# A change to a kernel

A Trainium2 kernel in Tile for eight cores. Each change is traced through the code before it is run; then its result is given, and at the end why.

## The inputs

From the reference program:

~~~python
D_MODEL = 1024
BATCH = 1
SEQ = 512
DEPTH = 1
HEAD_DIM = 64
N_HEADS_FOX = 8
N_HEADS_DSA = 8
N_IDX_HEADS = 8
IDX_DIM = 64
TOPK_MAX = 256
Q_BLOCK = 128
N_BUCKETS = 32
MAX_DISTANCE = 128
D_FF = 2816
EPS = 1e-6
NEG_INF = -1e30
FOX_W = N_HEADS_FOX * HEAD_DIM
DSA_W = N_HEADS_DSA * HEAD_DIM
IDX_Q_W = N_IDX_HEADS * IDX_DIM
IN_SPLITS = (FOX_W, FOX_W, FOX_W, N_HEADS_FOX,
             DSA_W, HEAD_DIM, HEAD_DIM,
             IDX_Q_W, IDX_DIM, N_IDX_HEADS,
             D_MODEL, D_MODEL)
IN_WIDTH = 3 * FOX_W + N_HEADS_FOX + DSA_W + 2 * HEAD_DIM + IDX_Q_W + IDX_DIM + N_IDX_HEADS + 2 * D_MODEL
kernel_name = "hybrid_fox_dsa_macaron_gated"
_drawn_inputs = setup_float32
def setup_float32(seed: int = 0) -> dict:
    key = jax.random.key(0)
    ks = jax.random.split(key, 24)
    f32 = jnp.float32
    def dense(k, fan_in, fan_out):
        return jax.random.normal(k, (fan_in, fan_out), f32) * fan_in ** -0.5
    def gain(k, n):
        return 1.0 + 0.02 * jax.random.normal(k, (n,), f32)
    return {
        "x": jax.random.normal(ks[0], (BATCH, SEQ, D_MODEL), f32),
        "ffn1_norm": gain(ks[1], D_MODEL),
        "ffn1_w_gate": dense(ks[2], D_MODEL, D_FF),
        "ffn1_w_up": dense(ks[3], D_MODEL, D_FF),
        "ffn1_w_down": dense(ks[4], D_FF, D_MODEL),
        "mix_norm": gain(ks[5], D_MODEL),
        "w_in": dense(ks[6], D_MODEL, IN_WIDTH),
        "b_forget": 1.0 + 0.1 * jax.random.normal(ks[7], (N_HEADS_FOX,), f32),
        "fox_q_norm": gain(ks[8], HEAD_DIM),
        "fox_k_norm": gain(ks[9], HEAD_DIM),
        "dsa_q_norm": gain(ks[10], HEAD_DIM),
        "dsa_k_norm": gain(ks[11], HEAD_DIM),
        "rel_bias": 0.5 * jax.random.normal(ks[12], (N_BUCKETS, N_HEADS_DSA), f32),
        "w_branch_a": dense(ks[13], FOX_W, D_MODEL),
        "w_branch_b": dense(ks[14], DSA_W, D_MODEL),
        "w_out": dense(ks[15], D_MODEL, D_MODEL),
        "ffn2_norm": gain(ks[16], D_MODEL),
        "ffn2_w_gate": dense(ks[17], D_MODEL, D_FF),
        "ffn2_w_up": dense(ks[18], D_MODEL, D_FF),
        "ffn2_w_down": dense(ks[19], D_FF, D_MODEL),
    }
def setup_float32(seed=0):
    import zlib
    import numpy as np
    out = dict(_drawn_inputs(seed))
    spreads = {}
    factors = {'ffn1_norm': 4.753,
     'mix_norm': 4.041,
     'b_forget': 4.808,
     'fox_q_norm': 8.0,
     'fox_k_norm': 8.0,
     'dsa_q_norm': 8.0,
     'dsa_k_norm': 8.0,
     'ffn2_norm': 7.522,
     'rel_bias': 3.072}
    for name, (base, spread) in spreads.items():
        noise = np.random.default_rng([zlib.crc32(name.encode()), seed]).standard_normal(out[name].shape)
        drawn = base * np.exp(spread * noise) if base else spread * noise
        out[name] = __import__('jax').numpy.asarray(drawn.astype(out[name].dtype))
    for name, factor in factors.items():
        out[name] = (out[name] * factor).astype(out[name].dtype)
    return out
def setup_inputs():
    return {k: jnp.asarray(v).astype(jnp.bfloat16) for k, v in setup_float32(0).items()}
~~~

## The kernel

This version passes the check below. Parts that the changes do not touch are left out, as marked.

~~~python
import math
from contextlib import ExitStack
import numpy as np
import ml_dtypes
from concourse import mybir
import concourse.bass as bass
dt = mybir.dt
A = mybir.AluOpType
AF = mybir.ActivationFunctionType
X = mybir.AxisListType.X
F32, F16, BF, FR = dt.float32, dt.float16, dt.bfloat16, dt.float32r
GROUPS = [list(range(8))]
AX = ("core_a", "core_b", "hbm")
EPS = 1e-6
WARM = 6
ET = mybir.EngineType
KO = (0, 2, 4, 6, 1, 3, 5, 7)
MT = [(0, 128), (128, 128), (256, 96)]
NEG = -1e30
def input_shard_spec():
    s = {}
    for n in ("ffn1", "ffn2"):
        s[n + "_w_gate"] = (None, AX)
        s[n + "_w_up"] = (None, AX)
        s[n + "_w_down"] = (AX, None)
    return s
def _bucket(rel):
    relf = np.maximum(rel, 1).astype(np.float32)
    large = 16 + (np.log(relf / np.float32(16)) / np.float32(math.log(8.0)) * np.float32(16)).astype(np.int32)
    large = np.minimum(large, 31)
    return np.where(rel < 16, rel, large)
# ... lines 32 to 70 left out
class Arena:
    def __init__(self, pool, limit):
        self.pool, self.limit, self.placed = pool, limit, []
    def __call__(self, name, shape, dtype, s, e):
        n = int(np.prod(shape[1:])) * {F32: 4, FR: 4, F16: 2, BF: 2}[dtype]
        n = (n + 31) // 32 * 32
        busy = sorted((o, o + m) for o, m, a, b in self.placed if not (b < s or e < a))
        off = 0
        for lo, hi in busy:
            if off + n <= lo:
                break
            off = max(off, hi)
        assert off + n <= self.limit, (name, off, n)
        self.placed.append((off, n, s, e))
        return self.pool.tile(list(shape), dtype, name=name, offset=off)
def kernel(tc, ins, outs):
    nc = tc.nc
    with tc.sbuf_pool(name="sb", bufs=1) as sb, tc.psum_pool(name="ps", bufs=1) as pp:
        _body(tc, nc, ins, outs, sb, pp)
def _body(tc, nc, ins, outs, sb, pp):
    V, S, G, T = nc.vector, nc.scalar, nc.gpsimd, nc.tensor
    al = Arena(sb, 206 * 1024)
    seq = [0]
    def bank(i):
        seq[0] += 1
        return pp.tile([128, 512], F32, name=f"bk{seq[0]}", tag=f"b{i}")
    def mm(o, l, r, start, stop):
        T.matmul(o, l, r, start=start, stop=stop, skip_group_check=True)
    d = {k: v[tuple([slice(None)] * len(v.shape))] for k, v in ins.items()}
    c_id, c_oh, c_bf, c_fm, c_im = _consts(nc)
    xr = d["x"][0]
    w_idx = al("w_idx", [128, 8, 712], BF, 0, 4)
    w_mid = al("w_mid", [128, 8, 2056], BF, 0, 4)
    w_gat = [al(f"w_gat{i}", [128, 8, 1024], BF, 2, 4) for i in range(2)]
    idt = al("idt", [128, 128], BF, 0, 9)
# ... lines 106 to 114 left out
    x_sb = [al(f"x_sb{t}", [128, 1024], BF, 0, 0) for t in range(4)]
    wg = al("wg", [128, 8, 352], BF, 0, 0)
    wu = al("wu", [128, 8, 352], BF, 0, 0)
    wd = al("wd", [128, 3, 1024], BF, 0, 1)
# ... lines 119 to 121 left out
    flip = cb[:, 1024:1152]
    identf, onesf, swapf, meanf, two_i = (cf[:, i * 128:(i + 1) * 128] for i in range(5))
    G.memset(onesf, 1.0)
    G.memset(meanf, 1.0 / 1024)
    S.preload_act_table_set("exp_and_others")
    nc.scalar.dma_start(out=idt[:], in_=c_id[:, :])
    ng1 = al("ng1", [8, 128], BF, 0, 0)
    ng2 = al("ng2", [20, 128], BF, 0, 0)
    nc.scalar.dma_start(out=ng1[:], in_=d["ffn1_norm"].rearrange("(k p) -> k p", p=128))
    xv = xr.rearrange("(t p) d -> p t d", p=128)
    for t in range(4):
        nc.sync.dma_start(out=x_sb[t][:], in_=xv[:, t, :])
    nc.sync.dma_start(out=wg[:], in_=d["ffn1_w_gate"].rearrange("(k p) f -> p k f", p=128))
    nc.sync.dma_start(out=wu[:], in_=d["ffn1_w_up"].rearrange("(k p) f -> p k f", p=128))
    bfb = al("bfb", [8, 1], BF, 0, 9)
    rb = al("rb", [64, 8], BF, 0, 0)
    G.memset(rb[:], 1.0)
    for i, n in enumerate(("mix_norm", "ffn2_norm")):
        G.dma_start(out=ng2[i * 8:(i + 1) * 8, :], in_=d[n].rearrange("(k p) -> k p", p=128))
    for i, n in enumerate(("fox_q_norm", "fox_k_norm", "dsa_q_norm", "dsa_k_norm")):
        G.dma_start(out=ng2[16 + i:17 + i, :].rearrange("o (a b) -> o a b", a=2),
                    in_=d[n].unsqueeze(0).unsqueeze(0).to_broadcast([1, 2, 64]))
    G.dma_start(out=bfb[:], in_=d["b_forget"].unsqueeze(1))
    G.dma_start(out=rb[0:32, :], in_=d["rel_bias"])
    pid = nc.sync.partition_id()
    xo = al("xo", [64, 1024], BF, 0, 1)
    nc.sync.dma_start(out=oht[:], in_=c_oh[:, bass.ds(448 - pid * 64, 576)])
    nc.sync.dma_start(out=xo[:], in_=xr[bass.ds(pid * 64, 64), :])
    for mt, (o, m) in enumerate(MT):
        nc.sync.dma_start(out=wd[0:m, mt, :], in_=d["ffn1_w_down"][o:o + m, :])
    wv = d["w_in"].rearrange("(k p) f -> p k f", p=128)
    nc.sync.dma_start(out=cb[:], in_=c_bf[:, :])
    nc.sync.dma_start(out=w_idx[:], in_=wv[:, :, 2056:2768])
    nc.sync.dma_start(out=imask[:], in_=c_im[bass.ds(pid, 1), :, :].rearrange("o p k -> (o p) k"))
    nc.sync.dma_start(out=fmask[:], in_=c_fm[bass.ds(pid, 1), :, :].rearrange("o p k -> (o p) k"))
    wa = al("wa", [128, 4, 1024], BF, 2, 6)
    wb = al("wb", [128, 4, 1024], BF, 2, 6)
    bt0 = al("bt0", [128, 4, 512], BF, 0, 1)
# ... lines 160 to 166 left out
    with tc.manual_schedule(engines={ET.PE}):
# ... lines 168 to 171 left out
        for i in range(9):
            mm(b[:], zw[:, 0:128], zw, True, True)
        wikd = al("wikd", [128, 8, 128], BF, 0, 2)
        wdkd = al("wdkd", [128, 8, 128], BF, 0, 3)
# ... lines 176 to 178 left out
        for hf in range(2):
            G.tensor_copy(wikd[:, :, hf * 64:hf * 64 + 64], w_idx[:, :, 640:704])
            G.tensor_copy(wdkd[:, :, hf * 64:hf * 64 + 64], w_idx[:, :, 0:64])
        V.tensor_copy(identf, ident)
        for h in range(2):
            G.tensor_copy(swapf[:, h * 64:h * 64 + 64], ident[:, 64 - h * 64:128 - h * 64])
        G.tensor_scalar(out=two_i, in0=ident, scalar1=2.0, scalar2=None, op0=A.mult)
        b = bank(7)
        mm(b[:, 0:8], ng1[:], ident[0:8, 0:8], True, True)
        V.tensor_copy(gcol[:, 0:8], b[:, 0:8])
        hi = [al(f"hi{k}", [128, 512], FR, 0, 0) for k in range(8)]
# ... lines 190 to 198 left out
        def sumsq(t):
            V.tensor_tensor_reduce(out=sq_j2[:], in0=x_sb[t][:], in1=x_sb[t][:], scale=1.0, scalar=0.0, op0=A.mult, op1=A.add,
                                   accum_out=ss[:, t:t + 1])
# ... lines 202 to 205 left out
        for i in range(4):
            seq[0] += 1
            pts.append(pp.tile([128, 1024], BF, name=f"pt{i}", tag=f"b{3 + i}"))
# ... lines 209 to 221 left out
        V.tensor_scalar(out=ms4, in0=ss, scalar1=1.0 / 1024, scalar2=EPS, op0=A.mult, op1=A.add)
        G.tensor_tensor(out=rs4, in0=ms4, in1=mhalf, op=A.pow)
# ... lines 224 to 259 left out
        def ep1(mt, m, pg, pu):
            i = mt % 2
            g, t_, c = tg[i][0:m, :], tt[i][0:m, :], tcn[i][0:m, :]
            V.tensor_tensor(out=g, in0=pg[0:m, :], in1=R1f[0:m, :], op=A.mult)
            tanhs.append(S.activation(out=t_, in_=g, func=AF.Tanh, scale=0.5))
            V.tensor_tensor(out=c, in0=pu[0:m, :], in1=R1f[0:m, :], op=A.mult)
            V.tensor_tensor(out=c, in0=c, in1=g, op=A.mult)
            V.scalar_tensor_tensor(out=ah[mt][0:m, :], in0=t_, scalar=1.0, in1=c, op0=A.add, op1=A.mult)
        gb = [[bank(i) for i in ((0, 1), (2, 7))[mt]] for mt in range(2)]
        def part(mts, w):
            for k in KO:
                for mt in mts:
                    o, m = MT[mt]
                    mm(gb[mt][w][0:m, :], wr[w][:, k, o:o + m], hi[k][:], k == KO[0], k == KO[7])
# ... lines 274 to 285 left out
    tscr = nc.dram_tensor("tscr", [8, 576], BF)
    with tc.manual_schedule(engines={ET.SP}):
        nc.sync.dma_start(out=tscr[:, :], in_=tsb[:])
        nc.sync.dma_start(out=w_mid[:, :, 512:1024], in_=wv[:, :, 512:1024])
        for h in range(8):
            src = tscr[h:h + 1, 0:512]
            src = bass.AP(src.tensor, src.offset, [[1, 64], [1, 512]])
            nc.sync.dma_start(out=bt0[(h % 2) * 64:(h % 2) * 64 + 64, h // 2, :], in_=src)
        nc.sync.dma_start(out=w_mid[:, :, 1536:2056], in_=wv[:, :, 1536:2056])
    qbdF = al("qbdF", [128, 4, 128], F16, 1, 5)
    qbdD = al("qbdD", [128, 4, 128], F16, 1, 5)
    G.memset(qbdF[:], 0.0)
    G.memset(qbdD[:], 0.0)
    Q = [al(f"Q{i}", [128, 8, 128 if i < 3 else 64], F32, 0, 1) for i in range(5)]
    IKA = al("IKA", [128, 8, 128], F16, 0, 4)
    KA = al("KA", [128, 8, 320], F16, 0, 5)
    VA = al("VA", [128, 4, 576], F16, 0, 5)
    CUM = al("CUM", [40, 8, 64], BF, 0, 5)
    P = [al(f"P{i}", [128, 8, 128 if i < 3 else 64], F32, 1, 1) for i in range(5)]
    x1T = al("x1T", [128, 8, 64], F32, 1, 6)
    xg = al("xg", [128, 8, 64], F32, 1, 2)
    xh = al("xh", [128, 8, 64], F16, 1, 4)
    xl = al("xl", [128, 8, 64], F16, 1, 2)
    sq = al("sq", [128, 8, 64], F32, 1, 2)
    with tc.collective(replica_groups=GROUPS, shared_outs=[t[:] for t in Q] + [IKA[:], KA[:], VA[:], CUM[:]], sems=9) as cc:
        def xch(i, o, src, **kw):
            n = cc.remote_dma_broadcast_einops(o, src, remote_sem=cc.sems[i], **kw)
            cc.wait_inc(cc.sems[i], n, acquire=[o])
        def fin(ct, b):
            n = ct // 2 if ct < 6 else ct - 3
            o = P[n][:].rearrange("p s (c t) -> p s c t", c=2)[:, :, ct % 2, :] if ct < 6 else P[n][:]
            (V.tensor_copy if ct % 2 else S.copy)(o, b[:].rearrange("p (s t) -> p s t", s=8))
            if ct % 2 or ct == 6:
                xch(n, Q[n][:], P[n][:], rearrange="R p S f -> S p R f")
        def down(ct, b, mts):
            for mt in mts:
                m = MT[mt][1]
                mm(b[:], wdr[0:m, mt, ct * 128:(ct + 1) * 128], ah[mt][0:m, :], mt == 0, mt == 2)
        with tc.manual_schedule(engines={ET.PE}):
            bs = [bank(i) for i in (0, 1, 2, 7, 5, 6, 3, 4)]
            for ct in range(6):
# ... lines 327 to 337 left out
        def late(after, *loads):
            for t, _, _ in loads:
                G.tensor_copy(t, after)
            for _, o, i in loads:
                nc.sync.dma_start(out=o, in_=i)
        wo_v = d["w_out"].rearrange("(k p) f -> p k f", p=128)
        def late_v():
            S.copy(w_gat[0][0:1, 0, 512:513], vx[0:1, 0:1])
            loads = [(w_gat[0][:, :, 512:1024], wv[:, :, 3280:3792]),
                     (w_gat[1][:], wv[:, :, 3792:4816]), (wo[:], wo_v),
                     (wb[:], d["w_branch_b"].rearrange("(k p) f -> p k f", p=128)),
                     (wg2[:], d["ffn2_w_gate"].rearrange("(k p) f -> p k f", p=128)),
                     (wu2[:], d["ffn2_w_up"].rearrange("(k p) f -> p k f", p=128))]
            for o, i in loads:
                nc.sync.dma_start(out=o, in_=i)
        def middle():
            bI, bM, bK = bank(0), bank(4), bank(1)
            for t in (w_mid[0:1, 0, 0:1], wa[0:1, 0, 0:1]):
                V.tensor_copy(t, P[4][0:1, 0, 0:1])
            nc.sync.dma_start(out=w_mid[:, :, 0:512], in_=wv[:, :, 0:512])
            nc.sync.dma_start(out=wa[:], in_=d["w_branch_a"].rearrange("(k p) f -> p k f", p=128))
            CH = ((0, 2), (2, 4), (4, 6), (6, 7), (7, 8))
            fl = lambda t, ch: t[:, CH[ch][0]:CH[ch][1], :].rearrange("p c t -> p (c t)")
            def red(ch):
                V.tensor_reduce(out=fl(xg, ch), in_=Q[ch][:].rearrange("p r f -> p f r"), axis=X, op=A.add)
            def resid(ch, src=None):
                V.scalar_tensor_tensor(out=fl(x1T, ch), in0=fl(xg, ch) if src is None else src, scalar=0.25, in1=fl(xoT, ch),
                                       op0=A.mult, op1=A.add)
            def gain(ch):
                cs = slice(*CH[ch])
                V.tensor_tensor(out=xg[:, cs, :], in0=x1T[:, cs, :],
                                in1=gcol[:, 8:16][:, cs].unsqueeze(2).to_broadcast([128, CH[ch][1] - CH[ch][0], 64]), op=A.mult)
            def high(ch, eng):
                (V.tensor_copy if eng is V else S.copy)(fl(xh, ch), fl(xg, ch))
            def low(ch):
                V.tensor_tensor(out=fl(xl, ch), in0=fl(xg, ch), in1=fl(xh, ch), op=A.subtract)
            def square(ch):
                S.activation(out=fl(sq, ch), in_=fl(x1T, ch), func=AF.Square)
            def keys(ch):
                ks = range(*CH[ch])
                for pi, h in enumerate((xh, xl)):
                    for k in ks:
                        mm(bK[:, 0:64], wikd[:, k, :], h[:, k, :], k == first and pi == 0, k == 7 and pi == 1)
                    if pi == 0:
                        for k in ks:
                            mm(bM[:, 0:64], meanf, sq[:, k, :], k == first, k == 7)
            def queries(ch):
                ks = range(*CH[ch])
                for pi, h in enumerate((xh, xl)):
                    for k in ks:
                        for j in range(4):
                            mm(bI[:, j * 64:(j + 1) * 64], w_idx[:, k, 128 + j * 128:256 + j * 128], h[:, k, :],
                               k == first and pi == 0 and j == 0, k == 7 and pi == 1)
                        mm(bI[:, 320:384], wiwd[:, k, :], h[:, k, :], False, k == 7 and pi == 1)
            first = 2
            for j in range(4):
                b = bank((2, 7, 5, 6)[j])
                mm(b[:], flip, bt0[:, j, :], True, True)
                S.copy(btile[:, j, :], b[:])
            bR = bank(3)
            for r in range(8):
                mm(bR[:, 0:128], identf, Q[0][:, r, :], r == 0, r == 7)
            red(1)
            resid(1)
            gain(1)
            high(1, S)
            square(1)
            resid(0, bR[:, 0:128])
            gain(0)
            high(0, S)
            square(0)
            low(1)
            red(2)
            low(0)
            resid(2)
            gain(2)
            high(2, S)
            square(2)
            red(3)
            low(2)
            resid(3)
            gain(3)
            high(3, S)
            square(3)
            red(4)
            low(3)
            resid(4)
            square(4)
            gain(4)
            high(4, V)
            low(4)
            keys(1)
            queries(1)
            keys(0)
            queries(0)
            keys(2)
            keys(3)
            keys(4)
            queries(2)
            queries(3)
            queries(4)
            S.activation(out=lnr[:], in_=bM[:, 0:64], func=AF.Ln, bias=epsc)
            S.activation(out=R1[:], in_=lnr[:], func=AF.Exp, scale=-0.5)
            V.tensor_scalar(out=epr[:], in0=bM[:, 0:64], scalar1=EPS, scalar2=8 * EPS, op0=A.add, op1=A.mult)
            V.tensor_tensor(out=ikf[:], in0=bK[:, 0:64], in1=R1[:], op=A.mult)
            V.tensor_copy(ikx[:, 0:64], ikf[:])
            V.tensor_tensor(out=ikx[:, 64:128], in0=ikf[:], in1=ikx[:, 0:64], op=A.subtract)
            xch(5, IKA[:], ikx[:], repeat="R p f -> S p R f")
            V.tensor_copy(w_mid[0:1, 0, 1024:1025], ikx[0:1, 64:65])
            V.tensor_copy(w_gat[0][0:1, 0, 0:1], ikx[0:1, 64:65])
            nc.sync.dma_start(out=w_mid[:, :, 1024:1536], in_=wv[:, :, 1024:1536])
            nc.sync.dma_start(out=w_gat[0][:, :, 0:512], in_=wv[:, :, 2768:3280])
            S.copy(iqh[:], bI[:, 0:256])
            V.tensor_copy(iwr[:], bI[0:8, 320:384].unsqueeze(1).to_broadcast([8, 2, 64]))
            V.tensor_tensor(out=iql[:], in0=bI[:, 0:256], in1=iqh[:], op=A.subtract)
            bW, bKK, bQ, bV = bank(6), bank(2), bank(5), bank(3)
            for k in range(8):
                mm(bW[0:8, 64:128], w_mid[:, k, 1536:1544], xh[:, k, :], k == 0, k == 7)
            for k in range(8):
                mm(bKK[:, 256:320], wdkd[:, k, :], xh[:, k, :], k == 0, k == 7)
            mm(bW[:, 448:456], iwr[:].rearrange("p a t -> p (a t)"), identf[0:8, 0:8], True, True)
            mm(bW[0:64, 200:201], R1[0:1, :], onesf[0:1, 0:1], True, True)
            for j in range(4):
                for k in range(8):
                    mm(bKK[:, j * 64:(j + 1) * 64], w_mid[:, k, 512 + j * 128:640 + j * 128], xh[:, k, :], k == 0, k == 7)
            V.tensor_copy(bfc, bfb[:])
            V.tensor_tensor(out=zf[:], in0=bW[0:8, 64:128], in1=R1[0:8, :], op=A.mult)
            V.tensor_copy(wq[:], bW[:, 448:456])
            V.tensor_copy(R1c, bW[0:64, 200:201])
            V.tensor_scalar(out=zf[:], in0=zf[:], scalar1=bfc, scalar2=None, op0=A.add)
            V.scalar_tensor_tensor(out=za[:], in0=zf[:], scalar=-1.0, in1=zf[:], op0=A.mult, op1=A.max)
            S.activation(out=za[:], in_=za[:], func=AF.Exp, scale=-1.0)
            S.activation(out=za[:], in_=za[:], func=AF.Ln, bias=1.0)
            V.tensor_scalar(out=ghalf, in0=gcol[:, 16:24], scalar1=0.5, scalar2=None, op0=A.mult)
            V.scalar_tensor_tensor(out=lf[:], in0=zf[:], scalar=0.0, in1=za[:], op0=A.min, op1=A.subtract)
            V.tensor_tensor_scan(out=lcl[:], data0=onesf[0:8, 0:64], data1=lf[:], initial=0.0, op0=A.mult, op1=A.subtract)
            V.tensor_copy(cl[0:8, :], lcl[:])
            V.tensor_tensor(out=cl[32:40, :], in0=lcl[:], in1=cl[0:8, :], op=A.subtract)
            xch(8, CUM[:], cl[:], repeat="R p f -> S p R f")
            S.activation(out=dsq[:], in_=bKK[:, 0:320], func=AF.Square)
            V.tensor_tensor(out=xn[:], in0=xh[:], in1=R1[:].unsqueeze(1).to_broadcast([128, 8, 64]), op=A.mult)
            ikv = IKA[:].rearrange("p (a b) f -> p a b f", b=2)
            for g in range(2):
                bb = (bank(6), bank(7)) if g == 0 else (bank(0), bank(1))
                for jj in range(2):
                    j = 2 * g + jj
                    for pi, (qq, c) in enumerate(((iqh, 0), (iql, 0), (iqh, 1))):
                        for s in range(2):
                            for r in range(2):
                                rr = slice(r * 64, r * 64 + 64)
                                mm(bb[r][s * 64:s * 64 + 64, jj * 256:jj * 256 + 256].rearrange("p (a t) -> p a t", a=4),
                                   qq[rr, j * 64:(j + 1) * 64], ikv[rr, :, s, c * 64:(c + 1) * 64], pi == 0, pi == 2)
                for r in range(2):
                    S.activation(out=rl[2 * g + r][:], in_=bb[r][:], func=AF.Relu)
            b7k = bank(4)
            e8 = lambda n: epr[:].unsqueeze(1).to_broadcast([128, n, 64])
            mm(b7k[:, 0:320].rearrange("p (a t) -> p a t", t=64), ones_b, e8(5), True, False)
            mm(b7k[:, 0:320], blk, dsq[:], False, True)
            S.activation(out=rd[:], in_=b7k[:, 0:320], func=AF.Ln)
            S.activation(out=rd[:], in_=rd[:], func=AF.Exp, scale=-0.5)
            heads = [(g, r, jj) for g in range(2) for jj in range(2) for r in range(2)]
            for n, (g, r, jj) in enumerate(heads):
                h = 2 * (2 * g + jj) + r
                src = rl[2 * g + r][:, jj * 256:jj * 256 + 256]
                w = wq[:, h:h + 1]
                if n == 1:
                    V.tensor_scalar(out=wk[:], in0=src, scalar1=w, scalar2=None, op0=A.mult)
                else:
                    o = (acc, wk)[n % 2]
                    V.scalar_tensor_tensor(out=o[:], in0=src, scalar=w, in1=imask[:] if n == 0 else o[:],
                                           op0=A.mult, op1=A.add)
                if n == 6:
                    V.tensor_tensor(out=kx[:], in0=bKK[:, 0:320], in1=rd[:], op=A.mult)
                    xch(6, KA[:], kx[:], repeat="R p f -> S p R f")
            V.tensor_tensor(out=acc[:], in0=acc[:], in1=wk[:], op=A.add)
            def topk(r):
                src = acc if r == 0 else wk
                V.max(srt[:, r * 8:r * 8 + 8], src[:])
                if r < 15:
                    V.match_replace(out=wk[:], in_to_replace=srt[:, r * 8:r * 8 + 8], in_values=src[:], imm_value=-3e38)
            for k in range(8):
                mm(bV[0:64, :], xh[:, k, :], w_mid[:, k, 1024:1536], k == 0, k == 7)
            bDv = bank(4)
            for k in range(8):
                mm(bDv[0:64, 128:192], xh[:, k, :], w_idx[:, k, 64:128], k == 0, k == 7)
            S.activation(out=vx[:, 0:512], in_=bV[0:64, :], func=AF.Copy, scale=R1c)
            S.activation(out=vx[:, 512:576], in_=bDv[0:64, 128:192], func=AF.Copy, scale=R1c)
            late_v()
            xch(7, VA[:], vx[:], repeat="R (s i) f -> S (R i) s f", sizes=dict(s=4))
            for c0, w0 in ((0, 0), (256, 1544)):
                for j in range(4):
                    for k in range(8):
                        mm(bQ[:, c0 + j * 64:c0 + j * 64 + 64], w_mid[:, k, w0 + j * 128:w0 + j * 128 + 128], xh[:, k, :], k == 0, k == 7)
            S.activation(out=qsq[:], in_=bQ[:], func=AF.Square)
            b7q = bank(6)
            mm(b7q[:].rearrange("p (a t) -> p a t", t=64), ones_b, e8(8), True, False)
            mm(b7q[:], blk, qsq[:], False, True)
            for gi in range(2):
                c = slice(gi * 256, gi * 256 + 256)
                S.activation(out=tq[:, c], in_=bQ[:, c], func=AF.Copy, scale=qkg[:, gi:gi + 1])
            S.activation(out=rq[:], in_=b7q[:], func=AF.Ln)
            S.activation(out=rq[:], in_=rq[:], func=AF.Exp, scale=-0.5)
            S.preload_act_table_set("exp_and_others")
            topk(0)
            topk(1)
            V.tensor_tensor_scan(out=off[:, 1:9], data0=onesf[0:40, 0:8], data1=CUM[:, :, 63], initial=0.0, op0=A.mult, op1=A.add)
            V.tensor_copy(offb[0:40, :], off[:, 0:8])
            V.tensor_tensor(out=offb[64:104, :], in0=off[:, 0:8], in1=offb[0:40, :], op=A.subtract)
            def gate(i, b, cts):
                for ct in cts:
                    for k in range(8):
                        mm(b[:, ct * 64:(ct + 1) * 64], w_gat[i][:, k, ct * 128:(ct + 1) * 128], xn[:, k, :], k == 0, k == 7)
            def gate_tanh(i, b):
                S.activation(out=eg[i][:], in_=b[:], func=AF.Tanh, scale=0.5)
            st = {}
            SB = (7, 0, 4, 5, 7, 0, 4, 5)
            TB = (6, 3, 6, 3, 7, 0, 4, 5)
            def cums(n):
                b = st[n] = bank(SB[n])
                mm(b[:], sel[0:40, n * 128:(n + 1) * 128], CUM[:].rearrange("p r t -> p (r t)"), True, False)
                mm(b[:].rearrange("p (r t) -> p r t", r=8), sel[0:104, n * 128:(n + 1) * 128],
                   offb[:].unsqueeze(2).to_broadcast([104, 8, 64]), False, False)
            def scores(n):
                kd, j = n // 4, n % 4
                if kd:
                    st[n] = bank(SB[n])
                qb = qbdF if kd == 0 else qbdD
                kk = KA[:, :, j * 64:(j + 1) * 64] if kd == 0 else KA[:, :, 256:320]
                mm(st[n][:].rearrange("p (r t) -> p r t", r=8), qb[:, j, :], kk, kd == 1, kd == 0)
            def choose(n):
                for s, dp in enumerate((dup0, dup1)):
                    mm(st[n][:].rearrange("p (a b t) -> p a b t", b=2, t=64)[:, :, s, :], dp,
                       msel[:].rearrange("p (a t) -> p a t", a=4), False, s == 1)
            def top(n):
                kd, j, i = n // 4, n % 4, n % 4
                V.tensor_tensor_reduce(out=L[i][:], in0=st[n][:], in1=fmask[:] if kd == 0 else btile[:, j, :], scale=-1.0,
                                       scalar=3e38, op0=A.add, op1=A.min, accum_out=stt[:, n, 0:1])
                S.activation(out=Pm[i][:].rearrange("p (s r i) -> p r s i", s=4, r=8),
                             in_=L[i][:].rearrange("p (r s i) -> p r s i", s=4, r=8), func=AF.Exp,
                             scale=-1.0, bias=stt[:, n, 0:1], accum_out=stt[:, n, 1:2])
            def diag(n, eng):
                V.reciprocal(out=stt[:, n, 1:2], in_=stt[:, n, 1:2])
                eng.tensor_scalar(out=dgs[n % 4][:], in0=identf, scalar1=stt[:, n, 1:2], scalar2=None, op0=A.mult)
            def trans(n):
                i = n % 4
                b = st[n, "t"] = bank(TB[n])
                for s in range(4):
                    mm(b[:, s * 128:(s + 1) * 128], Pm[i][:, s * 128:(s + 1) * 128], dgs[i][:], True, True)
            def ptev(n, eng):
                (V.tensor_copy if eng is V else S.copy)(PT[n % 4][:], st[n, "t"][:])
            def pvm(n, bo):
                kd, j, i = n // 4, n % 4, n % 4
                for hf in range(2):
                    c0 = (2 * j + hf) * 64 if kd == 0 else 512
                    for s in range(4):
                        mm(bo[hf * 64:hf * 64 + 64, j * 64:(j + 1) * 64], VA[:, s, c0:c0 + 64],
                           PT[i][:, s * 128 + hf * 64:s * 128 + hf * 64 + 64], s == 0, s == 3)
            def branch(i, b, w, cts):
                for ct in cts:
                    for k in range(4):
                        mm(b[:, ct * 64:(ct + 1) * 64], w[:, k, ct * 128:(ct + 1) * 128], oTs[i][:, k * 64:(k + 1) * 64], k == 0, k == 3)
            def qput(gi, o):
                for hf in range(2):
                    h = slice(hf * 64, hf * 64 + 64)
                    c = slice(gi * 256, gi * 256 + 256)
                    V.tensor_tensor(out=o[h, :, hf * 64:hf * 64 + 64], in0=tq[h, c].rearrange("p (a t) -> p a t", t=64),
                                    in1=rq[h, c].rearrange("p (a t) -> p a t", t=64), op=A.mult)
            for n in range(4):
                cums(n)
            topk(2)
            topk(3)
            topk(4)
            qput(0, qbdF)
            for n in range(4):
                scores(n)
            topk(5)
            qput(1, qbdD)
            bg = bank(1)
            gate(0, bg, range(0, 4))
            top(0)
            topk(6)
            top(1)
            diag(0, G)
            topk(7)
            top(2)
            diag(1, G)
            bo = bank(2)
            trans(0)
            ptev(0, S)
            gate(0, bg, range(4, 6))
            topk(8)
            top(3)
            diag(2, G)
            trans(1)
            ptev(1, S)
            pvm(0, bo)
            gate(0, bg, range(6, 8))
            topk(9)
            diag(3, G)
            trans(2)
            ptev(2, S)
            pvm(1, bo)
            gate_tanh(0, bg)
            trans(3)
            ptev(3, S)
            pvm(2, bo)
            pvm(3, bo)
            S.copy(oTs[0][:], bo[:, 0:256])
            for n in range(4, 8):
                scores(n)
            bg = bank(6)
            gate(1, bg, range(0, 4))
            b = bank(3)
            branch(0, b, wa, range(8))
            S.copy(brs[:], b[:])
            G.tensor_tensor(out=eg[0][:], in0=eg[0][:], in1=brs[:], op=A.mult)
            G.tensor_tensor(out=mg[0][:].rearrange("p a t -> p (a t)"), in0=eg[0][:], in1=brs[:], op=A.add)
            for r in range(10, 16):
                topk(r)
            bS = bank(1)
            mm(bS[:, 0:128], swapf, srt[:], True, True)
            V.tensor_tensor(out=mrg[:], in0=srt[:], in1=bS[:, 127::-1], op=A.max)
            V.tensor_reduce(out=thr, in_=mrg[:], axis=X, op=A.min)
            V.tensor_scalar(out=msel[:], in0=acc[:], scalar1=thr, scalar2=NEG, op0=A.is_lt, op1=A.mult)
            for n in range(4, 8):
                choose(n)
            bO[:] = [bank(1), bank(2)]
            for hf in range(2):
                mm(bO[hf][:, 0:256], two_i, x1T[:, 4 * hf:4 * hf + 4, :].rearrange("p a t -> p (a t)"), True, False)
            bo = bank(3)
            def recip(n):
                V.reciprocal(out=stt[:, n, 1:2], in_=stt[:, n, 1:2])
            def dscale(n):
                V.tensor_scalar(out=dgs[n % 4][:], in0=identf, scalar1=stt[:, n, 1:2], scalar2=None, op0=A.mult)
            top(4)
            top(5)
            top(6)
            recip(4)
            top(7)
            dscale(4)
            recip(5)
            recip(6)
            dscale(5)
            dscale(6)
            recip(7)
            trans(4)
            gate(1, bg, range(4, 6))
            dscale(7)
            trans(5)
            gate(1, bg, range(6, 8))
            ptev(4, V)
            ptev(5, S)
            trans(6)
            ptev(6, S)
            trans(7)
            ptev(7, V)
            gate_tanh(1, bg)
            pvm(5, bo)
            pvm(4, bo)
            pvm(6, bo)
            pvm(7, bo)
            S.copy(oTs[1][:], bo[:, 0:256])
            S.preload_act_table_set("natural_log_exp_and_others")
            b = bank(7)
            for hf in range(2):
                branch(1, b, wb, range(4 * hf, 4 * hf + 4))
                c = slice(hf * 256, hf * 256 + 256)
                m0, m1 = (t[:].rearrange("p a t -> p (a t)")[:, c] for t in mg)
                V.scalar_tensor_tensor(out=eg[1][:, c], in0=eg[1][:, c], scalar=1.0, in1=b[:, c], op0=A.add, op1=A.mult)
                V.tensor_tensor(out=m1, in0=eg[1][:, c], in1=m0, op=A.add)
                b = bank(0)
        bO = []
        def out_proj(i, hf, ks):
            for c in range(4):
                ct = 4 * hf + c
                for k in ks:
                    mm(bO[hf][:, c * 64:(c + 1) * 64], wo[:, k, ct * 128:(ct + 1) * 128], mg[i][:, k, :], False, k == 7)
        lnr = al("lnr", [128, 64], F32, 2, 2)
        R1 = al("R1", [128, 64], F32, 2, 5)
        epr = al("epr", [128, 64], BF, 2, 3)
        ikf = al("ikf", [128, 64], F32, 2, 2)
# ... lines 719 to 721 left out
        iwr = al("iwr", [8, 2, 64], F32, 2, 4)
        wq = al("wq", [128, 8], F32, 2, 4)
        xn = al("xn", [128, 8, 64], F16, 2, 5)
        zf = al("zf", [8, 64], F32, 3, 3)
        za = al("za", [8, 64], F32, 3, 3)
        lf = al("lf", [8, 64], F32, 3, 4)
        bfc = small[0:8, 21:22]
        R1c = small[0:64, 20:21]
        thr = small[:, 22:23]
        ghalf = small[:, 24:32]
        acc = al("acc", [128, 256], F32, 3, 4)
        wk = al("wk", [128, 256], F32, 3, 4)
        srt = al("srt", [128, 128], F32, 3, 4)
        mrg = al("mrg", [128, 128], F32, 3, 4)
        msel = al("msel", [128, 256], BF, 3, 5)
        rl = [al(f"rl{i}", [128, 512], F32, 3, 4) for i in range(4)]
        tq, brs = rl[0], rl[1]
        qsq = al("qsq", [128, 512], BF, 3, 3)
        dsq = al("dsq", [128, 320], BF, 3, 3)
        kx = al("kx", [128, 320], F16, 3, 4)
        vx = al("vx", [64, 576], F16, 3, 4)
        rq = al("rq", [128, 512], F32, 3, 4)
        rd = al("rd", [128, 320], F32, 3, 5)
        lcl = al("lcl", [8, 64], F32, 3, 4)
        eg = [al(f"eg{i}", [128, 512], F32, 3, 6) for i in range(2)]
        mg = [al(f"mg{i}", [128, 8, 64], F16, 4, 6) for i in range(2)]
        L = [al(f"L{i}", [128, 512], F32, 4, 5) for i in range(4)]
        Pm = [al(f"Pm{i}", [128, 512], F16, 4, 5) for i in range(4)]
        PT = [al(f"PT{i}", [128, 512], F16, 4, 5) for i in range(4)]
# ... lines 751 to 757 left out
    HA = [al(f"HA{i}", [128, 8, 256], F16, 5, 7) for i in range(2)]
# ... lines 759 to 761 left out
    OU = [al(f"OU{i}", [128, 8, 128], BF, 5, 8) for i in range(4)]
# ... lines 763 to 767 left out
    with tc.collective(replica_groups=GROUPS, shared_outs=[t[:] for t in HA + [R2A, X2N] + Q2 + OU], sems=12) as cc:
        def xch(i, o, src, **kw):
            n = cc.remote_dma_broadcast_einops(o, src, remote_sem=cc.sems[i], **kw)
            cc.wait_inc(cc.sems[i], n, acquire=[o])
# ... lines 772 to 776 left out
        for hf in range(2):
# ... lines 778 to 792 left out
        S.activation(out=R2o[:], in_=b[:, 0:64], func=AF.Ln, bias=epsc)
# ... lines 794 to 797 left out
        for hf in range(2):
# ... lines 799 to 811 left out
        def ep2(mt, m, pg, pu):
            i = mt % 2
            g, t_, c = ug[i][0:m, :], ut[i][0:m, :], uc[i][0:m, :]
            V.tensor_tensor(out=g, in0=pg[0:m, :], in1=R2f[0:m, :], op=A.mult)
            S.activation(out=t_, in_=g, func=AF.Tanh, scale=0.5)
            V.tensor_tensor(out=c, in0=pu[0:m, :], in1=g, op=A.mult)
            V.scalar_tensor_tensor(out=a2[mt][0:m, :], in0=t_, scalar=1.0, in1=c, op0=A.add, op1=A.mult)
        gu = {mt: [bank(i) for i in ((0, 1), (2, 7), (3, 4))[mt]] for mt in range(3)}
        rtok = small[:, 48:52]
        def gu_mm(mt, ks, inner):
            o, m = MT[mt]
            order = [(k, w) for k in ks for w in range(2)] if inner else [(k, w) for w in range(2) for k in ks]
            for k, w in order:
                mm(gu[mt][w][0:m, :], (wg2, wu2)[w][:, k, o:o + m], hv[k // 4][:, k % 4], k == 0, k == 7)
# ... lines 826 to 840 left out
        def down2(s, mts):
            if s not in banks:
                p = ((5, 6), (0, 1), (2, 7), (3, 4))[s]
                banks[s] = (bank(p[0]), bank(p[1]))
            for mt in mts:
                m = MT[mt][1]
                lh = a2[mt][0:m, s * 128:(s + 1) * 128]
                for hf in range(2):
                    mm(banks[s][hf][:], lh, wd2[0:m, mt, hf * 512:(hf + 1) * 512], mt == 0, mt == 2)
        def send(s):
            V.tensor_scalar(out=P2[s][:, 0:512], in0=banks[s][0][:], scalar1=rtok[:, s:s + 1], scalar2=None, op0=A.mult)
            S.activation(out=P2[s][:, 512:1024], in_=banks[s][1][:], func=AF.Copy, scale=rtok[:, s:s + 1])
            xch(3 + s, Q2[s][:], P2[s][:].rearrange("p (S c) -> p S c", S=8), rearrange="R p S c -> S p R c")
        def total(s):
            b = bank(5 + s % 2)
            mm(b[:, 0:128], ident, X2N[:, s, :], True, False)
            for r in range(8):
                mm(b[:, 0:128], ident, Q2[s][:, r, :], False, r == 7)
            S.activation(out=os_[s][:], in_=b[:, 0:128], func=AF.Copy, scale=0.25)
            xch(7 + s, OU[s][:], os_[s][:], repeat="R p c -> S p R c")
            nc.sync.dma_start(out=outs[0][0].rearrange("(r s i) d -> r s i d", r=8, s=4)[:, s, :, :],
                              in_=OU[s][:].rearrange("p r c -> p (r c)"))
# ... lines 863 to 874 left out
~~~

## The check

Each version is built for the chip and then run in the instruction-level simulator with its race detector on. The run must end, and the outputs must be finite and agree with the reference within bounds. A version can fail by a data race, a semaphore race, a deadlock, NaN or inf, wrong values, a read of memory that it has not written, or a refusal by the build. The simulator fills memory that was never written with NaN and refuses most reads of bytes that still belong to an earlier tile. Tile gives a tile its slot at its first write; tiles of one tag take their slots in the order in which the code first writes them, while other ready work may be reordered; a deadlock over slots is found when the kernel is built.

## Change 1, to the kernel above

~~~diff
--- before.py
+++ after.py
@@ -131,7 +131,9 @@
     xv = xr.rearrange("(t p) d -> p t d", p=128)
     for t in range(4):
         nc.sync.dma_start(out=x_sb[t][:], in_=xv[:, t, :])
-    nc.sync.dma_start(out=wg[:], in_=d["ffn1_w_gate"].rearrange("(k p) f -> p k f", p=128))
+    for i in range(2):
+        nc.sync.dma_start(out=wg[:].rearrange("p (k two) f -> p two k f", two=2)[:, i],
+                          in_=d["ffn1_w_gate"].rearrange("(k two p) f -> p two k f", two=2, p=128)[:, i])
     nc.sync.dma_start(out=wu[:], in_=d["ffn1_w_up"].rearrange("(k p) f -> p k f", p=128))
     bfb = al("bfb", [8, 1], BF, 0, 9)
     rb = al("rb", [64, 8], BF, 0, 0)
@@ -308,8 +310,10 @@
     xl = al("xl", [128, 8, 64], F16, 1, 2)
     sq = al("sq", [128, 8, 64], F32, 1, 2)
     with tc.collective(replica_groups=GROUPS, shared_outs=[t[:] for t in Q] + [IKA[:], KA[:], VA[:], CUM[:]], sems=9) as cc:
+        sent = {}
         def xch(i, o, src, **kw):
             n = cc.remote_dma_broadcast_einops(o, src, remote_sem=cc.sems[i], **kw)
+            sent[i] = next(x for x in reversed(nc.cur_bb.bb.instructions) if "RemoteDMABroadcast" in type(x).__name__)
             cc.wait_inc(cc.sems[i], n, acquire=[o])
         def fin(ct, b):
             n = ct // 2 if ct < 6 else ct - 3
@@ -369,8 +373,9 @@
                                 in1=gcol[:, 8:16][:, cs].unsqueeze(2).to_broadcast([128, CH[ch][1] - CH[ch][0], 64]), op=A.mult)
             def high(ch, eng):
                 (V.tensor_copy if eng is V else S.copy)(fl(xh, ch), fl(xg, ch))
-            def low(ch):
-                V.tensor_tensor(out=fl(xl, ch), in0=fl(xg, ch), in1=fl(xh, ch), op=A.subtract)
+            def low(ch, eng=G):
+                with tc.issue_after(sent[4]):
+                    eng.tensor_tensor(out=fl(xl, ch), in0=fl(xg, ch), in1=fl(xh, ch), op=A.subtract)
             def square(ch):
                 S.activation(out=fl(sq, ch), in_=fl(x1T, ch), func=AF.Square)
             def keys(ch):
@@ -397,6 +402,9 @@
             bR = bank(3)
             for r in range(8):
                 mm(bR[:, 0:128], identf, Q[0][:, r, :], r == 0, r == 7)
+            bR2 = bank(2)
+            for r in range(8):
+                mm(bR2[:, 0:128], identf, Q[2][:, r, :], r == 0, r == 7)
             red(1)
             resid(1)
             gain(1)
@@ -407,30 +415,29 @@
             high(0, S)
             square(0)
             low(1)
-            red(2)
-            low(0)
-            resid(2)
+            resid(2, bR2[:, 0:128])
             gain(2)
             high(2, S)
             square(2)
+            low(0)
             red(3)
-            low(2)
             resid(3)
             gain(3)
             high(3, S)
             square(3)
+            low(2)
             red(4)
             low(3)
             resid(4)
             square(4)
             gain(4)
             high(4, V)
-            low(4)
+            low(4, V)
             keys(1)
             queries(1)
             keys(0)
+            keys(2)
             queries(0)
-            keys(2)
             keys(3)
             keys(4)
             queries(2)
@@ -455,15 +462,14 @@
                 mm(bW[0:8, 64:128], w_mid[:, k, 1536:1544], xh[:, k, :], k == 0, k == 7)
             for k in range(8):
                 mm(bKK[:, 256:320], wdkd[:, k, :], xh[:, k, :], k == 0, k == 7)
+            def foxkeys(js):
+                for j in js:
+                    for k in range(8):
+                        mm(bKK[:, j * 64:(j + 1) * 64], w_mid[:, k, 512 + j * 128:640 + j * 128], xh[:, k, :], k == 0, k == 7)
             mm(bW[:, 448:456], iwr[:].rearrange("p a t -> p (a t)"), identf[0:8, 0:8], True, True)
             mm(bW[0:64, 200:201], R1[0:1, :], onesf[0:1, 0:1], True, True)
-            for j in range(4):
-                for k in range(8):
-                    mm(bKK[:, j * 64:(j + 1) * 64], w_mid[:, k, 512 + j * 128:640 + j * 128], xh[:, k, :], k == 0, k == 7)
             V.tensor_copy(bfc, bfb[:])
             V.tensor_tensor(out=zf[:], in0=bW[0:8, 64:128], in1=R1[0:8, :], op=A.mult)
-            V.tensor_copy(wq[:], bW[:, 448:456])
-            V.tensor_copy(R1c, bW[0:64, 200:201])
             V.tensor_scalar(out=zf[:], in0=zf[:], scalar1=bfc, scalar2=None, op0=A.add)
             V.scalar_tensor_tensor(out=za[:], in0=zf[:], scalar=-1.0, in1=zf[:], op0=A.mult, op1=A.max)
             S.activation(out=za[:], in_=za[:], func=AF.Exp, scale=-1.0)
@@ -474,11 +480,13 @@
             V.tensor_copy(cl[0:8, :], lcl[:])
             V.tensor_tensor(out=cl[32:40, :], in0=lcl[:], in1=cl[0:8, :], op=A.subtract)
             xch(8, CUM[:], cl[:], repeat="R p f -> S p R f")
-            S.activation(out=dsq[:], in_=bKK[:, 0:320], func=AF.Square)
-            V.tensor_tensor(out=xn[:], in0=xh[:], in1=R1[:].unsqueeze(1).to_broadcast([128, 8, 64]), op=A.mult)
+            V.tensor_copy(wq[:], bW[:, 448:456])
+            V.tensor_copy(R1c, bW[0:64, 200:201])
+            with tc.issue_after(sent[5]):
+                G.tensor_tensor(out=xn[:], in0=xh[:], in1=R1[:].unsqueeze(1).to_broadcast([128, 8, 64]), op=A.mult)
             ikv = IKA[:].rearrange("p (a b) f -> p a b f", b=2)
             for g in range(2):
-                bb = (bank(6), bank(7)) if g == 0 else (bank(0), bank(1))
+                bb = (bank(7), bank(3)) if g == 0 else (bank(1), bank(4))
                 for jj in range(2):
                     j = 2 * g + jj
                     for pi, (qq, c) in enumerate(((iqh, 0), (iql, 0), (iqh, 1))):
@@ -489,7 +497,9 @@
                                    qq[rr, j * 64:(j + 1) * 64], ikv[rr, :, s, c * 64:(c + 1) * 64], pi == 0, pi == 2)
                 for r in range(2):
                     S.activation(out=rl[2 * g + r][:], in_=bb[r][:], func=AF.Relu)
-            b7k = bank(4)
+            foxkeys(range(4))
+            S.activation(out=dsq[:], in_=bKK[:, 0:320], func=AF.Square)
+            b7k = bank(0)
             e8 = lambda n: epr[:].unsqueeze(1).to_broadcast([128, n, 64])
             mm(b7k[:, 0:320].rearrange("p (a t) -> p a t", t=64), ones_b, e8(5), True, False)
             mm(b7k[:, 0:320], blk, dsq[:], False, True)
@@ -506,15 +516,15 @@
                     o = (acc, wk)[n % 2]
                     V.scalar_tensor_tensor(out=o[:], in0=src, scalar=w, in1=imask[:] if n == 0 else o[:],
                                            op0=A.mult, op1=A.add)
-                if n == 6:
-                    V.tensor_tensor(out=kx[:], in0=bKK[:, 0:320], in1=rd[:], op=A.mult)
-                    xch(6, KA[:], kx[:], repeat="R p f -> S p R f")
             V.tensor_tensor(out=acc[:], in0=acc[:], in1=wk[:], op=A.add)
             def topk(r):
                 src = acc if r == 0 else wk
                 V.max(srt[:, r * 8:r * 8 + 8], src[:])
                 if r < 15:
                     V.match_replace(out=wk[:], in_to_replace=srt[:, r * 8:r * 8 + 8], in_values=src[:], imm_value=-3e38)
+            topk(0)
+            V.tensor_tensor(out=kx[:], in0=bKK[:, 0:320], in1=rd[:], op=A.mult)
+            xch(6, KA[:], kx[:], repeat="R p f -> S p R f")
             for k in range(8):
                 mm(bV[0:64, :], xh[:, k, :], w_mid[:, k, 1024:1536], k == 0, k == 7)
             bDv = bank(4)
@@ -538,7 +548,6 @@
             S.activation(out=rq[:], in_=b7q[:], func=AF.Ln)
             S.activation(out=rq[:], in_=rq[:], func=AF.Exp, scale=-0.5)
             S.preload_act_table_set("exp_and_others")
-            topk(0)
             topk(1)
             V.tensor_tensor_scan(out=off[:, 1:9], data0=onesf[0:40, 0:8], data1=CUM[:, :, 63], initial=0.0, op0=A.mult, op1=A.add)
             V.tensor_copy(offb[0:40, :], off[:, 0:8])
@@ -600,18 +609,19 @@
                 for hf in range(2):
                     h = slice(hf * 64, hf * 64 + 64)
                     c = slice(gi * 256, gi * 256 + 256)
-                    V.tensor_tensor(out=o[h, :, hf * 64:hf * 64 + 64], in0=tq[h, c].rearrange("p (a t) -> p a t", t=64),
-                                    in1=rq[h, c].rearrange("p (a t) -> p a t", t=64), op=A.mult)
+                    with tc.issue_after(sent[7]):
+                        G.tensor_tensor(out=o[h, :, hf * 64:hf * 64 + 64], in0=tq[h, c].rearrange("p (a t) -> p a t", t=64),
+                                        in1=rq[h, c].rearrange("p (a t) -> p a t", t=64), op=A.mult)
+            qput(0, qbdF)
+            qput(1, qbdD)
             for n in range(4):
                 cums(n)
             topk(2)
             topk(3)
             topk(4)
-            qput(0, qbdF)
             for n in range(4):
                 scores(n)
             topk(5)
-            qput(1, qbdD)
             bg = bank(1)
             gate(0, bg, range(0, 4))
             top(0)
@@ -647,24 +657,21 @@
                 scores(n)
             bg = bank(6)
             gate(1, bg, range(0, 4))
-            b = bank(3)
-            branch(0, b, wa, range(8))
-            S.copy(brs[:], b[:])
-            G.tensor_tensor(out=eg[0][:], in0=eg[0][:], in1=brs[:], op=A.mult)
-            G.tensor_tensor(out=mg[0][:].rearrange("p a t -> p (a t)"), in0=eg[0][:], in1=brs[:], op=A.add)
             for r in range(10, 16):
                 topk(r)
             bS = bank(1)
-            mm(bS[:, 0:128], swapf, srt[:], True, True)
+            mm(bS[:, 0:120], swapf, srt[:, 0:120], True, True)
+            mm(bS[:, 120:128], swapf, srt[:, 120:128], True, True)
             V.tensor_tensor(out=mrg[:], in0=srt[:], in1=bS[:, 127::-1], op=A.max)
             V.tensor_reduce(out=thr, in_=mrg[:], axis=X, op=A.min)
             V.tensor_scalar(out=msel[:], in0=acc[:], scalar1=thr, scalar2=NEG, op0=A.is_lt, op1=A.mult)
             for n in range(4, 8):
                 choose(n)
+            b = bank(3)
+            branch(0, b, wa, range(8))
             bO[:] = [bank(1), bank(2)]
             for hf in range(2):
                 mm(bO[hf][:, 0:256], two_i, x1T[:, 4 * hf:4 * hf + 4, :].rearrange("p a t -> p (a t)"), True, False)
-            bo = bank(3)
             def recip(n):
                 V.reciprocal(out=stt[:, n, 1:2], in_=stt[:, n, 1:2])
             def dscale(n):
@@ -681,6 +688,9 @@
             dscale(6)
             recip(7)
             trans(4)
+            S.copy(brs[:], b[:])
+            G.tensor_tensor(out=eg[0][:], in0=eg[0][:], in1=brs[:], op=A.mult)
+            G.tensor_tensor(out=mg[0][:].rearrange("p a t -> p (a t)"), in0=eg[0][:], in1=brs[:], op=A.add)
             gate(1, bg, range(4, 6))
             dscale(7)
             trans(5)
@@ -692,6 +702,7 @@
             trans(7)
             ptev(7, V)
             gate_tanh(1, bg)
+            bo = bank(3)
             pvm(5, bo)
             pvm(4, bo)
             pvm(6, bo)
~~~

### Trace

1. Hunks in order.
 - `wg` load becomes two DMAs, `two`=0 and 1, each [128, 4, 352].
 - `xch` of the first collective records `sent[i]`, the last `RemoteDMABroadcast` instruction.
 - `low` moves from V to G under `issue_after(sent[4])`; `low(4, V)` stays on V.
 - `bR2 = bank(2)` sums `Q[2]` on PE; `red(2)` goes; `low(0)`, `low(2)`, `keys(2)` are reordered.
 - The fox-key matmuls into `bKK` become `foxkeys`, run after the index scores; `wq`, `R1c` copies move after `xch(8, ...)`; `dsq` after `foxkeys`; `xn` goes to G.
 - `bb` banks become (7, 3) and (1, 4); `b7k` goes from bank 4 to 0.
 - `kx` and `xch(6)` move behind the heads loop and `topk(0)`, which moves up.
 - `qput` goes to G, both calls before `cums`.
 - `branch(0, ...)` moves after `choose`; `brs`, `eg[0]`, `mg[0]` after `trans(4)`; `bS` splits into 0:120 and 120:128; `bo = bank(3)` is taken later.

2. `wg`. Destination chunk is 2k+i, k=0..3. Source row is (2k+i)*128+p. For i=0, k=3: chunk 6, rows 768 to 895; for i=1, k=3: chunk 7, rows 896 to 1023. All eight chunks are written once. Partitions stay in dim 0, and the last dim is 352 contiguous BF elements on both sides. Some readers of `wg` lie in omitted lines; it is the same tile with the same bytes, so the tracked dependencies cover both DMAs.

3. `sent`. Does `sent[4]` exist at `low`? `fin` sends for ct 1, 3, 5, 6, 7, giving n = 0, 1, 2, 3, 4. `low` runs inside `middle`, whose call is not printed; `middle` reads `ikf`, `lnr`, `acc`, allocated after the down block, so its call follows. `sent[5]` is set by `xch(5, IKA...)` before `xn`, `sent[7]` by `xch(7, VA...)` before `qput`. Whether the class name matches cannot be read here; nothing printed contradicts it. For `low(4, V)` the edge applies only to instructions on the send's engine, so an edge on V is simply absent if the send is on another engine.

4. G operands. `low`: `xg` F32, `xh` F16, `xl` F16, all SBUF. `xn`: `xh` F16, `R1` F32 broadcast, SBUF. `qput`: `tq`=`rl[0]`, `rq` F32, out F16, partitions 0:64 or 64:128 alike in all three. The Trainium skill (GPSIMD engine) bars PSUM for this engine, and none of these is in PSUM. It also says that consecutive Pool instructions are not a barrier between cores; here each core reads its own partitions, and Tile supplies semaphores.

5. Could G block a send that a peer needs? `low(1)` waits for `Q[1]` from all cores; the edge places it behind send 4. Sends 0 to 3 come earlier in the code with earlier inputs `P[0..3]`. `xn` needs only local `xh`, `R1`. `qput` reads `tq` and `rq`; the edge places it behind send 7, and sends 5, 8 and 6 come earlier in the code. `kx` needs the heads, hence `IKA` from all cores; send 5 precedes. No cycle appears.

6. Chunk 2 residual. `bR2[:, 0:128]` sums r=0..7 with start at 0 and stop at 7, as for `Q[0]`; `Q[2]` is [128, 8, 128] F32. `resid(2, ...)` reads PSUM as its one PSUM input and writes `x1T`; `gain(2)` then writes `xg` chunk 2 before `high` and `low` read it. Nothing else needed `red(2)`'s value.

7. Accumulation of `bK`, `bM`, `bI`. Call order of keys is 1, 0, 2, 3, 4: start at k=2 (`first`), stop at k=7. Queries keep 1, 0, 2, 3, 4, starting once at k=2, j=0. The three tiles are banks 1, 4, 0, so moving `keys(2)` before `queries(0)` interleaves no starts in one bank.

8. Bank chains by first write.
 - 2: flip j=0, `bR2`, `bKK`, `bo`, `bO[1]`. `bKK` first writes after `resid(2)` reads; `bo` needs `kx`, issued earlier.
 - 3: `bR`, `bb` g=0 r=1, `bV`, trans 1, trans 3, branch `b`, last `bo`. `bV`'s tile() precedes `bb`'s, but its first write follows, after the Relu.
 - 4: `bM`, `bb` g=1 r=1, `bDv`, cums 2. `bM`'s readers `lnr` and `epr` come earlier.
 - 1: `bK`, `bb` g=1 r=0, `bg`, `bS`, `bO[0]`.
 - 0: `bI`, `b7k`, cums 1. Readers `iqh`, `iwr`, `iql` precede.
 - 7: flip j=1, `bb` g=0 r=0, cums 0. 6: `bW`, `b7q`; the later `wq`, `R1c` reads still precede `b7q`.
 Every old tile's last read is traced before the next one's first write, and none of those reads depends on the later write.

9. Row tiles in one bank. `bb[r]` uses rows r*64 to r*64+63 and keeps r=0 and r=1 in banks 7/3 and 1/4, so two row tiles never share a bank. `foxkeys` is full K into bank 2.

10. `bKK` bits. The 256:320 group closes before `foxkeys` starts; each j group runs k=0..7 whole. A start clears bits and not data, by the Trainium skill's PSUM rules, so `dsq` reads five finished groups. `bS`: the second start at 120:128 clears bits of finished columns 0:120 only; their data stays. `srt[:, 0:120]` is written by topk 0..14, the last eight by topk 15.

11. `topk(0)`. It reads `acc` after the `acc + wk` add, and overwrites `wk` after that read. Its later rounds still start at `topk(1)`. `wq` and `R1c` are written before heads and `vx`.

12. Branch move. `b` is written after `choose`, read by `S.copy(brs[:], b[:])` after `trans(4)`, and `pvm(5, bo)` then takes bank 3. Is S's copy blocked by something behind it on PE? It needs only `branch` and `wa`, ahead. PE's `pvm(5)` waits for that copy; the copy does not wait for pvm. The name `b` is rebound only later, at `b = bank(7)`. `oTs[0]` is complete before. `mg[0]` is read in the last branch loop, after its write.

13. Arena lifetimes. `brs` is `rl[1]`, stages 3 to 4, now written beside `L`, `Pm`, `PT` (4 to 5), which overlap it in stage and so not in bytes. Stage-5 tiles such as `HA` are written after `middle`. `dsq` (3,3) is done before the stage-4 tiles. No new SBUF tile is added.

14. Weighing. No fault was found in the printed lines. The riskiest new access is `bb[1]` in bank 3 with `bV` and the late `bo` behind it; the order of first writes and the Relu and `brs` copies close it. What remains is the unseen lookup behind `sent` and cross-core order of sends on G. The expectation is a pass.

Verdict before the run: it passes the check (chance of passing: 84 in 100).

### Result

The version passed the check.

## Why change 1 passed

A near version deadlocked:

~~~text
concourse.bass_interp.DeadlockException: Deadlock detected!
Tile bk65_1264 (needed by I-1341, InstMatmult from kernel.py::98) is waiting for a slot of tag 'b1' of pool 'ps' (bufs=1); all of that tag's slots are held by bk63_1260.
If the tiles on a line above must be live at the same time, raise bufs= for their tag or give some of them another tag.
Core 0, ins I-1342, InstMatmult from kernel.py::98 deadlocked waiting for instruction I-1341, InstMatmult from kernel.py::98 to start in instruction I-1342
Core 0, ins I-1343, InstMatmult from kernel.py::98 deadlocked waiting for instruction I-1342, InstMatmult from kernel.py::98 to start in instruction I-1343
[cut]
~~~

From that version to this one:

~~~diff
--- before.py
+++ after.py
@@ -673,5 +673,4 @@
             for hf in range(2):
                 mm(bO[hf][:, 0:256], two_i, x1T[:, 4 * hf:4 * hf + 4, :].rearrange("p a t -> p (a t)"), True, False)
-            bo = bank(1)
             def recip(n):
                 V.reciprocal(out=stt[:, n, 1:2], in_=stt[:, n, 1:2])
@@ -704,4 +703,5 @@
             ptev(7, V)
             gate_tanh(1, bg)
+            bo = bank(3)
             pvm(5, bo)
             pvm(4, bo)
~~~

The change takes the second `bo` after `gate_tanh(1, bg)` in `bank(3)`. The earlier tile there is the branch tile `b`, and its last reader is `S.copy(brs[:], b[:])`. That copy needs `branch(0, b, wa, range(8))` and the heads' earlier reads of `rl[1]`, which `brs` names, so the slot frees before `pvm(5, bo)` without any result of `bo`.

The near version had `bo = bank(1)` after the `two_i` matmuls. Its message says that `bk65_1264`, needed by I-1341, waits for tag `b1`, held by `bk63_1260`. The names count up in `bank`, but calls in left-out lines hide where the count stands. `bO[:] = [bank(1), bank(2)]` and then `bo = bank(1)` make two `b1` tiles two calls apart, as 63 and 65 are. `bS` and `bO[0]` are two calls apart as well, but with far more than four instructions between them. The suffixes fit one count over tiles and instructions: 1260 and 1261 for `bO`, 1262 and 1263 for the two `two_i` matmuls, 1264 for `bo`. Carried on through the printed calls, that count gives 1341 to the first matmul of `pvm(5, bo)`.

`bO[0]` is an open sum (`True, False`), finished by `out_proj` with stop at `k == 7`. For `i` = 1 that needs `mg[1]`, thus `eg[1]`, `branch(1, b, wb, ...)`, `oTs[1]` and `bo` itself. The calls of `out_proj` are left out, but its body shows the need. One slot cannot hold both.

A tile gets its slot at its first write, as the stated Tile rule has it, so the bank number decides, not the place of the `bank` call.

On a chip. No chip run of this version is shown, and a pass in the simulator leaves that open.

The trace in hindsight. The forecast was right. Step 12 decided it, with the bank 1 and bank 3 lists of step 8: `bO[0]` is the last tile that `middle` puts in bank 1, and `bo` follows a tile whose reader needs nothing of it. The near version's cycle through `out_proj` was not traced.

Step 5, "`kx` needs the heads": its operands are `bKK` and `rd`, with no head result.

Step 8, "Every old tile's last read is traced": bank 5 is missing (`bank(5)` of the flip loop, `bQ`, `cums(3)`, `scores(7)`, `trans(7)`), bank 6 omits the flip tile of j = 3, the tiles of `trans(0)` and `trans(2)` and the second `bg`, and banks 0, 4 and 7 stop at `cums`.

Step 4, "each core reads its own partitions": for the 64:128 `qput`, core 0 serves 64 to 79.

Step 12, "It needs only `branch` and `wa`": the copy into `brs` also waits for the heads' reads of `rl[1]`, which come earlier and need nothing of `bo`.

The run settles that the `sent` lookup succeeds. Steps 2, 3 and 6 touch left-out lines.

To carry over. When a PSUM tile is put on another tag of one slot, check that the last reader of the tag's previous tile does not need the new tile's result, above all when the previous tile is a sum still open.
